# A change to a kernel

A Trainium2 kernel in raw Bass. Each change is traced through the code before it is run; then its result is given, and at the end why.

## The inputs

From the reference program:

~~~python
D_MODEL = 1024
BATCH = 1
SEQ = 256
DEPTH = 2
N_MIXERS = 4
EPS = 1e-6
Q_BLOCK = 128
CHUNK = 128
MLA_HEADS = 8
MLA_NOPE = 128
MLA_ROPE = 64
MLA_V = 128
MLA_Q_LORA = 384
MLA_KV_LORA = 256
ROPE_THETA = 10000.0
DIFF_HEADS = 8
DIFF_HD = D_MODEL // (2 * DIFF_HEADS)
MLSTM_HEADS = 8
MLSTM_QK = D_MODEL // 2 // MLSTM_HEADS
MLSTM_V = D_MODEL // MLSTM_HEADS
RET_HEADS = D_MODEL // 256
RET_QK = 256
RET_V = 2 * D_MODEL // RET_HEADS
FFN_HIDDEN = 2816
CONV_W = 3
DEPTH_2 = 1
HEAD_DIM = 64
MOBA_HEADS = 8
MOBA_BLOCK = 256
MOBA_TOPK = 3
DSA_HEADS = 8
DSA_MAX_TOPK = 256
IDX_HEADS = 8
IDX_DIM = 64
N_GROUPS = 4
EXPERTS_PER_GROUP = 8
N_EXPERTS = N_GROUPS * EXPERTS_PER_GROUP
EXPERT_TOPK = 2
EXPERT_FF = 512
DISPATCH_BLOCK = 256
Q_CHUNK = 128
RMS_EPS = 1e-6
NEG = -1e30
MOBA_WIDTH = MOBA_HEADS * HEAD_DIM
DSA_WIDTH = DSA_HEADS * HEAD_DIM
IDX_SCALE = (IDX_HEADS * IDX_DIM) ** -0.5
IN_COLS = sum(IN_SIZES)
SPLIT_POINTS = tuple(int(v) for v in np.cumsum(IN_SIZES)[:-1])
def setup_inputs(seed=0):
    out = dict(first_inputs(seed))
    for name, value in second_inputs(seed + 1).items():
        if name != "x":
            out[name + "_2"] = value
    return out
def setup_inputs(seed=0):
    import zlib
    import numpy as np
    out = dict(_drawn_inputs(seed))
    spreads = {}
    factors = {'ffn_conv_b': 3.262,
     'diff_subln_g': 3.859,
     'g_mix_2': 4.96,
     'g_ffn_2': 4.033,
     'b_group_2': 8.0,
     'b_expert_2': 8.0,
     'g_final_2': 2.836}
    for name, (base, spread) in spreads.items():
        noise = np.random.default_rng([zlib.crc32(name.encode()), seed]).standard_normal(out[name].shape)
        drawn = base * np.exp(spread * noise) if base else spread * noise
        out[name] = __import__('jax').numpy.asarray(drawn.astype(out[name].dtype))
    for name, factor in factors.items():
        out[name] = (out[name] * factor).astype(out[name].dtype)
    return out
~~~

## The kernel

This version passes the check below. Parts that the changes do not touch are left out, as marked.

~~~python
from contextlib import ExitStack
import numpy as np
import concourse.bass as bass
from concourse import mybir
F32 = mybir.dt.float32
F32R = mybir.dt.float32r
I32 = mybir.dt.int32
ALU = mybir.AluOpType
ACT = mybir.ActivationFunctionType
AX = mybir.AxisListType.X
P = 128
S = 256
NT = S // P
D = 1024
KT = D // P
EPS = 1e-6
NEG = -1e30
QL, KVL = 384, 256
MH, MN, MR = 8, 128, 64
# ... lines 20 to 22 left out
HD_SCALE = float(HD) ** -0.5
F = 2816
FT = F // P
# ... lines 26 to 41 left out
C_ID, C_TRI, C_ONE, C_IOTA = 0, 128, 256, 384
# ... lines 43 to 65 left out
STAGES = {"mla_att": (MH, 1), "diff_att": (DH, 2), "hyb_att": (8, 2)}
QKV = ["q0", "k0", "q1", "k1", "q2", "v0", "k2", "v1", "q3", "v2", "k3", "v3"]
GATES = {1: [0, 1], 2: [2], 3: [3], 4: [4], 5: [5], 6: [6], 7: [7]}
def plan():
    G, A, BANK, TURN = {}, {}, [], []
# ... lines 71 to 78 left out
    def groups(name, n, banks=None):
        G[name] = len(BANK)
        for x in range(n):
            one(banks and banks[x])
# ... lines 83 to 95 left out
        steps, two = STAGES[name]
# ... lines 97 to 122 left out
            groups("par", 3, [4, 5, 6])
        elif s == 6:
            groups("mla_o", 4, [4, 5, 6, 7])
# ... lines 126 to 128 left out
    groups("x2", 4, [0, 1, 2, 3])
    groups("diff_q", 5, [4, 5, 6, 7, 2])
    def diff_beside(s):
        if s in (6, 8, 10):
            groups(f"diff_t{s // 2 - 3}", 1, [2])
        if s in (0, 4):
            groups(f"diff_v{s // 4}", 2, [4, 5])
        elif s in (1, 3, 5):
            groups(f"diff_q{s}", 1, [6])
        elif s == 7:
# ... lines 139 to 145 stand in the diff
    groups("caus", 1, [3])
    def hyb_beside(s):
        if s == 0:
            groups("vb", 2, [2, 4])
# ... lines 150 to 168 left out
def build(nc, A, cst, out):
    G, A_, BANK, TURNS, W = plan()
    ctx = ExitStack()
    with ctx:
        def sb(name, shape, dt=F32):
            return ctx.enter_context(nc.sbuf_tensor(name, shape, dt))
        def sem(name):
            return ctx.enter_context(nc.semaphore(name))
        bank = [ctx.enter_context(nc.psum_tensor(f"bank{b}", [P, 512], F32)) for b in range(8)]
        with nc.sbuf_tensor("raw", [P, RING, PIECE], F32) as raw, \
                nc.sbuf_tensor("parts", [P, PARTS, 2, PIECE], F32R) as both:
            high, low = both[:, :, 0, :], both[:, :, 1, :]
        ring = sb("ring", [P, 3 * RING, HALF])
        cs = sb("cs", [P, C_END])
        prow = sb("prow", [P, 5, P])
# ... lines 184 to 189 stand in the diff
        h = sb("h", [P, NT, D])
        xn = sb("xn", [P, NT, D])
        with nc.sbuf_tensor("xh", [P, KT, S], F32R) as xh, nc.sbuf_tensor("xl", [P, KT, S], F32R) as xl:
            pass
        xspare = sb("xspare", [P, 2 * HALF])
        hh, hl = sb("hh", [P, 4, S], F32R), sb("hl", [P, 4, S], F32R)
        st = sb("st", [P, 64])
# ... lines 197 to 199 left out
        def view(at, n):
            return room[:, at:at + n]
# ... lines 202 to 217 left out
        def duo(x, j, t, k0=0, n=S):
            i = (2 * x + j) % 6
            at = S * t + k0
# ... lines 221 to 223 left out
        cq, ckv = (xh[:, 0:3], xl[:, 0:3]), (xh[:, 3:5], xl[:, 3:5])
        qaT, kaT = r3(view(0, 1024), b=S), r3(view(1024, 1024), b=S)
        qbT, kbT = r3(view(2048, 1024), b=S), r3(view(3072, 1024), b=S)
# ... lines 227 to 232 stand in the diff
        diag = r3(view(7168, NT * P), b=P)
        scale_row = lamp[:, :, :].rearrange("p a b -> p (a b)")
# ... lines 235 to 257 left out
        bank_full = [sem(f"bank_full{b}") for b in range(8)]
        bank_moved = [sem(f"bank_moved{b}") for b in range(8)]
        arrived, second_half = [sem(f"arrived{c}") for c in range(SLOTS)], [sem(f"second_half{x}") for x in range(3)]
        slots_used = sem("slots_used")
        piece_here = [sem(f"piece_here{b}") for b in range(RING)]
        high_ready, low_ready, pieces_used = sem("high_ready"), sem("low_ready"), sem("pieces_used")
        x_high = sem("x_high")
        gpre_here, gpost_here = sem("gpre_here"), sem("gpost_here")
        s_const, s_tables, s_rows, s_x, s_gains, s_mla = (
            sem(n) for n in ("s_const", "s_tables", "s_rows", "s_x", "s_gains", "s_mla"))
# ... lines 268 to 274 stand in the diff
        pair_squares, logged = sem("pair_squares"), sem("logged")
        o_ready, scored, diag_ready = sem("o_ready"), sem("scored"), sem("diag_ready")
        rectified, gate_scaled = sem("rectified"), sem("gate_scaled")
        lam_dots, lam_exps = sem("lam_dots"), sem("lam_exps")
        up_full, centre, conv_done = sem("up_full"), sem("centre"), sem("conv_done")
        conv_step, g_squared, g_inner, tanhed, g_half, hid_high, hid_ready = (
            sem(n) for n in ("conv_step", "g_squared", "g_inner", "tanhed", "g_half", "hid_high", "hid_ready"))
        params_set, ffn_full = sem("params_set"), sem("ffn_full")
        rows_scaled, row_scale, maxima, logits_exp, mask_ready, flag_ready = (
            sem(n) for n in ("rows_scaled", "row_scale", "maxima", "logits_exp", "mask_ready", "flag_ready"))
        sel_ready, xg_full, xg_ready, h1_full, h3_full, silu_ready, hidden_ready = (
            sem(n) for n in ("sel_ready", "xg_full", "xg_ready", "h1_full", "h3_full", "silu_ready", "hidden_ready"))
        hidT_full, hidT_ready, selT_full, selT_ready, y_full, y_high, y_low, pos_step, moe_full = (
            sem(n) for n in ("hidT_full", "hidT_ready", "selT_full", "selT_ready", "y_full", "y_high", "y_low",
                             "pos_step", "moe_full"))
# ... lines 290 to 295 stand in the diff
            eng.wait_ge(bank_moved[BANK[g]], TURNS[g] + 1)
        tail = [(W["end"] - RING + x) % RING for x in range(RING)]
# ... lines 298 to 312 left out
        ident = cs[:, C_ID:C_ID + P]
# ... lines 314 to 323 left out
        HALVES = [(t, q) for q in range(2) for t in range(NT)]
        block = ctx.enter_context(nc.Block())
        @block.sync
        def _(sp):
            def load(p, moves, turn=0):
                if p >= RING:
                    sp.wait_ge(low_ready, p - RING + 1 + TURN * turn)
                for dst, src in moves:
                    sp.dma_start(dst, src).then_inc(piece_here[p % RING], 16)
# ... lines 333 to 339 left out
                    p += 1
            def rows_on(dst, src):
# ... lines 342 to 348 stand in the diff
                    sp.wait_ge(h_ready, 2 * n)
                for g in range(G["mla_down"], G["mla_down"] + 4) if n == 0 else ():
                    moved(sp, g)
                sp.dma_start(gpost[:, :], src.partition_broadcast(P)).then_inc(gpost_here, 16)
            for t in range(NT):
                sp.dma_start(h[:, t, :], A["x"][0, t * P:t * P + P, :]).then_inc(s_x, 16)
            sp.dma_start(cs[:, C_ID:C_ID + P], cst[:, C_ID:C_ID + P]).then_inc(s_const, 16)
# ... lines 356 to 359 left out
            sp.dma_start(cs[:, P:], cst[:, P:]).then_inc(s_tables, 16)
            sp.dma_start(gpost[:, 0:QL], A["mla_q_norm_g"][0].partition_broadcast(P)).then_inc(s_mla, 16)
            sp.dma_start(gpost[:, QL:QL + KVL], A["mla_kv_norm_g"][0].partition_broadcast(P)).then_inc(s_mla, 16)
# ... lines 363 to 365 left out
            for l in range(2):
                for w in range(2):
                    rows_on(prow[44 * w:44 * w + 44, 2 * l, :], A["ffn_conv_w"][l, w])
# ... lines 369 to 375 stand in the diff
            sp.dma_start(br[:, 0:NG], A["b_group_2"][0].partition_broadcast(P)).then_inc(s_gains, 16)
            sp.dma_start(br[:, NG:], A["b_expert_2"][0].partition_broadcast(P)).then_inc(s_gains, 16)
            sp.dma_start(wr[:, :, 0:NG], A["w_group_2"][0].rearrange("(p k) n -> p k n", p=P)).then_inc(s_gains, 16)
            sp.dma_start(wr[:, :, NG:], A["w_expert_2"][0].rearrange("(p k) n -> p k n", p=P)).then_inc(s_gains, 16)
# ... lines 380 to 389 left out
            def ffn(l, behind):
# ... lines 391 to 401 left out
                        ffn_up(b + 9 + 3 * s, l, 8 * i + (7 + 2 * s), i)
                        ffn_down(b + 10 + 3 * s, l, 4 * i + (2 + s), i)
# ... lines 404 to 410 stand in the diff
                n = int(name[1])
                if name[0] == "v":
                    piece = (4 * (n % 2), 4, 2048 + 512 * (n // 2), 512)
                else:
# ... lines 415 to 425 stand in the diff
            weights(W["qi"], w_in, [(0, 3, 3072, 584), (3, 3, 3072, 584), (6, 2, 3072, 584)])
            for name, at in [("qa", 0), ("ka", 512), ("va", 1024), ("qb", 1536), ("kb", 2048), ("vb", 2560)]:
                weights(W[name], w_in[:, at:at + 512], two)
            pre_gains(5, A["g_ffn_2"][0])
# ... lines 430 to 514 left out
        def _(pe):
            owed = [0]
            def behind(ins):
                if owed[0]:
                    ins.then_inc(pieces_used, owed[0])
                owed[0] = 0
            def begin(g):
                if TURNS[g]:
                    pe.wait_ge(bank_moved[BANK[g]], TURNS[g])
                return bank[BANK[g]]
            def end(ins, g):
                ins.then_inc(bank_full[BANK[g]], 1)
            def product(out_, a, b, start, stop):
                first = pe.matmul(out_, a[0], b[0], start=start, stop=False)
                pe.matmul(out_, a[0], b[1], start=False, stop=False)
                return first, pe.matmul(out_, a[1], b[0], start=False, stop=stop)
            def transposes(g, blocks):
                b = begin(g)
                at = 0
                for n, src in enumerate(blocks):
                    rows, cols = src.shape[0], src.shape[1]
                    ins = pe.transpose(b[0:cols, at:at + rows], src, ident[0:rows, 0:rows])
                    if n == 0 and len(blocks) > 1:
                        behind(ins)
                    at += rows
                end(ins, g)
            def x_transposed(name, site):
                for q in range(2):
                    for t in range(NT):
                        pe.wait_ge(xn_ready, 4 * site + 2 * q + t + 1)
# ... lines 545 to 560 stand in the diff
                k_all = k_all or sum(k_counts)
                k0 = k_from
                for n, ks in enumerate(k_counts):
# ... lines 564 to 566 left out
                    for ct in sorted(cols, key=lambda ct: group[ct]):
                        c, t = ct
                        at = sum(widths[:c])
                        if k0 == 0:
                            begin(group[ct])
                        for k in range(ks):
                            k_tile(k0 + k)
                            first, ins = product(bank[BANK[group[ct]]][:, 0:widths[c]],
# ... lines 575 to 582 left out
            def by_feature(g, ws, x, kt):
                b = begin(g)
                for n, w in enumerate(ws):
                    for k in range(kt):
                        k_tile(k)
                        first, ins = product(b[:, n * S:n * S + S], [y[:, k] for y in w], [y[:, k, :] for y in x],
# ... lines 589 to 680 left out
            def keys_values(n, p):
# ... lines 682 to 686 left out
                for t in range(NT):
                    b = begin(g + 2 + t)
                    for k in range(2):
                        _, ins = product(b[:, :].rearrange("p (h d) -> p h d", d=MN),
# ... lines 691 to 707 left out
            def mla_beside(s):
# ... lines 709 to 712 left out
                    keys_values(1, W["up"] + 5)
# ... lines 714 to 723 stand in the diff
                return ({0: [G["mla_q0"], G["mla_qrt0"], *range(G["mla_kv0"], G["mla_kv0"] + 4)],
# ... lines 725 to 733 left out
            def ffn(l):
                b = W[f"ffn{l}"]
                n0 = l * FT
                def up(p, j, turn=0):
                    pe.wait_ge(low_ready, p + 1 + TURN * turn)
                    w = [y[:, p % PARTS, :].rearrange("p (k a n) -> p k a n", a=2, n=P) for y in (high, low)]
                    for a in range(2):
                        for k in range(KT):
                            k_tile(k)
                            first, ins = product(bank[j % 4][:, a * S:a * S + S], [y[:, k, a, :] for y in w],
                                                 [y[:, k, :] for y in X], k == 0, k == KT - 1)
                            behind(first)
                    ins.then_inc(up_full, 1)
                    owed[0] += 1
# ... lines 748 to 764 stand in the diff
                for m in range(1, 3):
# ... lines 766 to 768 left out
                with pe.Fori(0, 2) as i:
                    for s in range(4):
                        up(b + 8 + 3 * s, 6 + 2 * s, i)
                        up(b + 9 + 3 * s, 7 + 2 * s, i)
# ... lines 773 to 782 stand in the diff
                by_feature(g, [[y[:, :, P * x:P * x + P] for y in w] for x in range(2)], X, KT)
# ... lines 784 to 810 left out
            square_out("diff_o", W["diff_wo"], X, 2, 1)
            outputs_transposed(3)
# ... lines 813 to 822 stand in the diff
                for t in range(NT):
# ... lines 824 to 846 left out
            for hd in range(8):
                b = begin(G["index"] + hd)
                at = 64 * (hd % 2)
# ... lines 850 to 941 left out
            for m in range(4):
                moved(pe, G["pb"] + m)
                by_token(G["hyb_o"], W["wout"] + m, ((xh[:, 4:8], xl[:, 4:8]), (hh, hl))[m // 2], [2], [512, 512],
                         lambda c, t: 2 * t + c, 2 * m, KT, x_from=4 * (m // 2))
            pe.wait_ge(s_gains, 16 * 5)
# ... lines 947 to 953 stand in the diff
                    if k % 4 == 0:
                        moved(pe, (G["x5b"] if t else G["x5"]) + k // 4)
                    ins = pe.matmul(b[:, 0:NG + NE], xT[:, k, t * P:t * P + P], wr[:, k, :], start=k == 0, stop=k == KT - 1)
# ... lines 957 to 1070 left out
        def _(act):
            ready = [0]
            def high_of(p, n=PIECE, turn=0):
# ... lines 1074 to 1076 left out
                act.activation(high[:, p % PARTS, 0:n], raw[:, p % RING, 0:n], ACT.Copy).then_inc(high_ready, 1)
            def split(last):
                while ready[0] <= min(last, W["end"] - 1):
                    high_of(ready[0], WIDTH[ready[0]])
                    ready[0] += 1
# ... lines 1082 to 1095 stand in the diff
            loads = [0]
            def load_table(func):
                loads[0] += 1
                act.activation(eps_t[:, loads[0]:loads[0] + 1], eps_t[:, 0:1], func)
            def copy(g, dst, src, func=ACT.Copy, scale=1.0):
                full(act, g)
                act.activation(dst, src, func, scale=scale).then_inc(bank_moved[BANK[g]], 1)
            def high_part(g, dst, src, scale=1.0):
                full(act, g)
                act.activation(dst, src, ACT.Copy, scale=scale).then_inc(x_high, 1)
            def high_tiles(name, order, n, first=0, scale=1.0, tiles=None):
                for x, (t, q) in list(enumerate(order))[tiles or slice(None)]:
# ... lines 1108 to 1123 stand in the diff
            def ffn_banks(l):
                return [(4 + n, lambda e, n=n: e.wait_ge(ffn_full, 4 * l + n + 1)) for n in range(4)]
# ... lines 1126 to 1228 left out
            def ffn(l):
                b = W[f"ffn{l}"]
                n0 = l * FT
# ... lines 1232 to 1236 left out
                with act.Fori(0, 2) as i:
                    for s in range(4):
                        for x in range(2):
# ... lines 1240 to 1245 left out
                            else:
                                highs = [lambda: high_of(p + 2, turn=i), lambda: None]
# ... lines 1248 to 1259 stand in the diff
                copy(g, view(512 * int(name[1]) + 2048 * (name[0] == "k"), 512), bank[BANK[g]][:, :],
                     scale=HD_SCALE if name[0] == "k" else 1.0)
# ... lines 1262 to 1277 left out
            def head_out(g, hd, b):
                if hd % 2:
                    full(act, g)
                    for x in range(4):
                        at = 2 * (hd - 1) + x
# ... lines 1283 to 1286 left out
                    act.activation(r, ss_o[:, 2 * hd - 2:2 * hd + 2], ACT.Ln, bias=eps_t[:, 0:1],
                                   scale=1.0 / P).then_inc(logged, 1)
                    act.wait_ge(logged, hd // 2 + 1)
                    act.activation(r, r, ACT.Exp, scale=-0.5).then_inc(guessed, 1)
            attention("diff_att", True, head_out, diff_beside)
            load_table(ACT.Abs_reciprocal_sqrt)
            split(W["diff_wo"] + 5)
# ... lines 1294 to 1304 stand in the diff
            split(W["qa"] + 3)
            copy(G["row"], scale_row, bank[BANK[G["row"]]][:, 0:S])
            for t in range(NT):
                tiles(G["qi_t"] + t, qiT, t, 4)
# ... lines 1309 to 1325 left out
            steps = STAGES["hyb_att"][0]
            sc, tr, ou = A_["hyb_att"]
            for s in range(steps + 3):
                c = s % 2
                split(W["vb"] + (used[s - 1] if s else 0) + 3)
                if s < steps:
                    act.wait_ge(neg_max, heads_done[0] + s + 1)
                    for j in range(2):
                        for t in range(NT):
                            act.activation(duo(s, j, t), sc_sb[:, c, j, t, :], ACT.Exp, bias=att[:, 1, c, j, t:t + 1],
                                           scale=-1.0, accum_out=att[:, 2, c, j, t:t + 1]).then_inc(exped, 1)
# ... lines 1337 to 1411 left out
        def _(dve):
            steps = [0]
            def link(ins):
                steps[0] += 1
                ins.then_inc(vec, 1)
                dve.wait_ge(vec, steps[0])
            def refined(dst, src, width=D, n=2):
                v2, a = ([st[:, at + x:at + x + 1] for x in range(n)] for at in (32, 48))
                y = [dst[:, x:x + 1] for x in range(n)]
                for x in range(n):
                    ins = dve.tensor_scalar(v2[x], src[:, x:x + 1], -0.5 / width, -0.5 * EPS, ALU.mult, ALU.add)
                link(ins)
                guesses[0] += 1
                dve.wait_ge(guessed, guesses[0])
                for x in range(n):
                    ins = dve.tensor_scalar(a[x], y[x], y[x], v2[x], ALU.mult, ALU.mult)
                link(ins)
                for x in range(n):
                    ins = dve.tensor_scalar(y[x], a[x], 1.5, y[x], ALU.add, ALU.mult)
                link(ins)
            guesses = [0]
            def spread(ap, *shape):
                return ap.unsqueeze(len(ap.shape)).to_broadcast([P, *shape])
            def blocks(ap, n):
                return ap[:, 0:n * P].rearrange("p (a b) -> p a b", b=P)
            x_parts = [0]
            def low_part(g, low_, high_, src, scale=None):
                x_parts[0] += 1
                dve.wait_ge(x_high, x_parts[0])
# ... lines 1441 to 1444 left out
                ins.then_inc(bank_moved[BANK[g]], 1)
            def low_tiles(name, order, n, first=0, scale=None):
                for i, (t, q) in enumerate(order):
# ... lines 1448 to 1497 stand in the diff
                    moved(dve, rotations[-2])
                return rt[:, len(rotations) % 2]
            def rope(g, t, nh, moves, off=0):
# ... lines 1501 to 1503 left out
                src = x.rearrange("p (h two d) -> p h two d", two=2, d=32)
                t2 = swapped[:, 0:nh * HD].rearrange("p (h two d) -> p h two d", two=2, d=32)
                cb = cos[:, t, :].unsqueeze(1).to_broadcast([P, nh, HD])
                scale = st[:, 28 + t:29 + t]
# ... lines 1508 to 1519 left out
            def rotated_queries(n):
# ... lines 1521 to 1524 left out
                src = bank[BANK[g]][:, 0:2 * P]
# ... lines 1526 to 1613 left out
            def mla_beside(s):
                if s in (0, 1):
                    rotated_queries(s + 2)
                elif s == 4:
                    for l in range(2):
                        g = G["par"] + l
                        full(dve, g)
                        dve.tensor_copy(convT[:, l].rearrange("p a b c -> p (a b c)"),
# ... lines 1622 to 1632 stand in the diff
                for a in range(2):
                    ins = dve.scalar_tensor_tensor(x[a][:, 1:S], u[a][:, 0:S - 1], par(0, a), x[a][:, 1:S],
                                                   ALU.mult, ALU.add)
# ... lines 1636 to 1647 left out
                dve.scalar_tensor_tensor(hh[:, b, :], u[0], 0.5, x[1], ALU.mult, ALU.mult).then_inc(hid_high, 1)
                dve.wait_ge(hid_high, n + 1)
                dve.tensor_tensor(hl[:, b, :], u[1], hh[:, b, :], ALU.subtract).then_inc(hid_ready, 1)
            def ffn(l):
                for j in range(6):
                    tile(l * FT + j, j % 4, lambda w, a: convT[:, l, w, a, j:j + 1])
                with dve.Fori(0, 2) as i:
                    dve.tensor_copy(cpar[:, :, :, :], convT[:, l, :, :, bass.ds(8 * i + 6, 8)]).then_inc(params_set, 1)
                    dve.wait_ge(params_set, i + (2 * l + 1))
                    for x in range(8):
# ... lines 1658 to 1664 stand in the diff
            lp = scratch[:, 0:2 * HD].rearrange("p (a d) -> p a d", a=2)
            link(dve.tensor_tensor(lp, lv[:, :, 0, :], lv[:, :, 1, :], ALU.mult))
            dve.tensor_reduce(st[:, 10:12], lp, AX, ALU.add).then_inc(lam_dots, 1)
# ... lines 1668 to 1686 left out
            def diff_beside(s):
                if s in (5, 7, 9, 11):
                    outputs_scaled((s - 5) // 2)
                elif s in (6, 8, 10):
# ... lines 1691 to 1701 stand in the diff
            ins.then_inc(diag_ready, 1)
# ... lines 1703 to 1800 left out
            for m in range(4):
# ... lines 1802 to 1807 left out
                dve.tensor_tensor(x, x, tanh_of[0][:, 512 * m:512 * m + 512], ALU.add).then_inc(gate_scaled, 1)
                hi, lo = (y[m // 2][:, 2 * (m % 2):2 * (m % 2) + 2, :].rearrange("p a b -> p (a b)") for y in mixed)
                low_part(g, lo, hi, x, 0.5)
            for t in range(NT):
                for hf in range(2):
                    g = G["hyb_o"] + 2 * t + hf
                    full(dve, g)
                    x = h[:, t, 512 * hf:512 * hf + 512]
                    dve.tensor_tensor(x, x, bank[BANK[g]][:, :], ALU.add).then_inc(bank_moved[BANK[g]], 1)
# ... lines 1817 to 1823 stand in the diff
            dve.memset(two_of, 3e38)
            dve.tensor_scalar(w4, cs[:, C_IOTA:C_IOTA + NG], -1.0, float(NG), ALU.mult, ALU.add)
            dve.wait_ge(h_squares, 2 * 5 + 2)
            refined(st[:, 16:18], st[:, 0:2])
            dve.tensor_copy(st[:, 22:24], st[:, 16:18]).then_inc(row_scale, 1)
            for t in range(NT):
                g = G["router1"] if t else G["router"]
                full(dve, g)
                dve.scalar_tensor_tensor(lg[:, t, :], bank[BANK[g]][:, 0:NG + NE], st[:, 16 + t:17 + t], br[:, :],
                                         ALU.mult, ALU.add).then_inc(bank_moved[BANK[g]], 1)
# ... lines 1834 to 1960 left out
~~~

## The check

Each version is built for the chip and then run in the instruction-level simulator with its race detector on. The run must end, and the outputs must be finite and agree with the reference within bounds. A version can fail by a data race, a semaphore race, a deadlock, NaN or inf, wrong values, a read of memory that it has not written, or a refusal by the build. The simulator fills memory that was never written with NaN and refuses most reads of bytes that still belong to an earlier tile.

## Change 1, to the kernel above

~~~diff
--- before.py
+++ after.py
@@ -139,7 +139,10 @@
             groups("diff_o", 4, [4, 5, 6, 7])
     attention("diff_att", diff_beside, ([0, 1, 7], 2, 3), paired=True)
     groups("diff_t3", 1, [2])
-    for name, n in [("x3", 4), ("x4", 4), ("qi", 4), ("row", 1), ("qa", 2), ("qi_t", 2),
+    groups("x3", 4)
+    groups("x4", 4, [0, 1, 2, 3])
+    groups("qi", 4, [0, 1, 2, 3])
+    for name, n in [("row", 1), ("qa", 2), ("qi_t", 2),
                     ("ki_t", 1), ("ka", 2), ("qa_t", 2), ("index", 8), ("va", 2), ("ka_t", 2), ("qb", 2), ("kb", 2),
                     ("qb_t", 2)]:
         groups(name, n)
@@ -184,6 +187,7 @@
         subT = sb("subT", [P, 1])
         convT = sb("convT", [P, 2, 4, 2, FT])
         gpre, gpost = sb("gpre", [P, D]), sb("gpost", [P, D])
+        gcol = sb("gcol", [P, 4 * KT])
         wr = sb("wr", [P, KT, NG + NE])
         br = sb("br", [P, NG + NE])
         lamp = sb("lamp", [P, 4, HD])
@@ -227,6 +231,7 @@
         va, vb = r3(view(6144, 1024), b=512), r3(view(7168, 1024), b=512)
         qiT, kiT = qrT, krT
         score = sb("score", [P, NT, S])
+        spread_r = score[:, :, 0:P]
         selm = r3(prow[:, 0:4, :].rearrange("p a b -> p (a b)"), b=S)
         work = [score[:, :, :], selm]
         tanh_of = [view(4096, 2048), view(0, 2048)]
@@ -268,7 +273,7 @@
         vec = sem("vec")
         h_ready, h_squares = sem("h_ready"), sem("h_squares")
         eps_set, sums_ready, guessed = sem("eps_set"), sem("sums_ready"), sem("guessed")
-        xn_ready, scales_ready = sem("xn_ready"), sem("scales_ready")
+        xn_ready, scales_ready, spread_ready = sem("xn_ready"), sem("scales_ready"), sem("spread_ready")
         down_squares = sem("down_squares")
         post_squares = sem("post_squares")
         neg_max, exped, probs = sem("neg_max"), sem("exped"), sem("probs")
@@ -290,6 +295,8 @@
         last_added, last_squares, last_sums, gained = (
             sem(n) for n in ("last_added", "last_squares", "last_sums", "gained"))
         out_ready, stored = [sem(f"out_ready{t}") for t in range(NT)], sem("stored")
+        def gain_of(site, k):
+            return gcol[:, KT * (site - 1) + k:KT * (site - 1) + k + 1]
         def full(eng, g):
             eng.wait_ge(bank_full[BANK[g]], TURNS[g] + 1)
         def moved(eng, g):
@@ -342,7 +349,7 @@
                 sp.dma_start(dst, src.rearrange("(r m) -> r m", m=P)).then_inc(s_rows, 16)
             def pre_gains(n, src):
                 if n:
-                    sp.wait_ge(xn_ready, 4 * n)
+                    sp.wait_ge(xn_ready, 4)
                 sp.dma_start(gpre[:, :], src.partition_broadcast(P)).then_inc(gpre_here, 16)
             def post_gains(n, src):
                 if n:
@@ -369,7 +376,8 @@
                 rows_on(prow[0:44, 1 + 2 * l, :], A["ffn_conv_w"][l, 2])
                 rows_on(prow[44:88, 1 + 2 * l, :], A["ffn_conv_b"][l])
             rows_on(prow[0:1, 4, :], A["diff_subln_g"][0])
-            pre_gains(1, A["norm_g"][0, 2])
+            for x, src in enumerate((A["norm_g"][0, 2], A["norm_g"][1, 0], A["norm_g"][1, 2], A["g_mix_2"][0])):
+                rows_on(prow[1 + KT * x:1 + KT * x + KT, 4, :], src)
             post_gains(0, A["norm_g"][0, 1])
             sp.dma_start(lamp[:, :, :].rearrange("p a b -> p (a b)"),
                          A["diff_lambda"][0].rearrange("a b -> (a b)").partition_broadcast(P)).then_inc(s_gains, 16)
@@ -404,7 +412,6 @@
                 ffn_down(b + 32, l, 10)
             square(W["mla_wo"], A["mla_w_o"][0])
             def behind0():
-                pre_gains(2, A["norm_g"][1, 0])
                 post_gains(1, A["norm_g"][0, 3])
             ffn(0, behind0)
             for x, name in enumerate(QKV):
@@ -415,11 +422,9 @@
                     piece = (0, 8, 1024 * (name[0] == "k") + 256 * n, 256)
                 weights(W["qkv"] + x, A["diff_w_qkv"][0], [piece])
                 if x == 4:
-                    pre_gains(3, A["norm_g"][1, 2])
                     post_gains(2, A["norm_g"][1, 1])
             square(W["diff_wo"], A["diff_w_o"][0])
             def behind1():
-                pre_gains(4, A["g_mix_2"][0])
                 post_gains(3, A["norm_g"][1, 3])
             ffn(1, behind1)
             w_in = A["w_in_2"][0]
@@ -545,16 +550,34 @@
                         transposes(G[name] + 2 * q + t, [xn[:, t, P * k:P * k + P] for k in range(4 * q, 4 * q + 4)])
                 for t in range(NT):
                     moved(pe, G[name] + t)
-                late.extend([G[name] + 2, G[name] + 3])
+                late.extend([(4, G[name] + 2), (4, G[name] + 3)])
+            def h_transposed(name, site, scaled):
+                b = [begin(G[name] + q) for q in range(4)]
+                for t in range(NT):
+                    if scaled:
+                        pe.wait_ge(spread_ready, 2 * (site - 1) + t + 1)
+                    else:
+                        pe.wait_ge(h_ready, 2 * (site - 1) + t + 1)
+                    for k in range(KT):
+                        at = S * (k % 2) + P * t
+                        dst, src = b[k // 2][:, at:at + P], h[:, t, P * k:P * k + P]
+                        if scaled:
+                            ins = pe.matmul(dst, src, spread_r[:, t], start=True, stop=True)
+                        else:
+                            ins = pe.transpose(dst, src, ident)
+                        if t == 0 and k == 0:
+                            behind(ins)
+                        if t and k % 2:
+                            end(ins, G[name] + k // 2)
+                late.extend([(2 * q, G[name] + q) for q in range(4)])
             def keep_clock(n, b, x=xh):
                 for _ in range(n):
                     pe.matmul(b[:, :], x[:, 0, 0:P], x[:, 0:2, :], start=True, stop=True)
-            WAIT = 32
+            WAIT = 16
             late = []
             def k_tile(k):
-                if k == 4:
-                    while late:
-                        moved(pe, late.pop(0))
+                while late and late[0][0] <= k:
+                    moved(pe, late.pop(0)[1])
             def by_token(g0, p0, x, k_counts, widths, order=None, k_from=0, k_all=None, x_from=0):
                 cols = [(c, t) for c in range(len(widths)) for t in range(NT)]
                 group = {ct: g0 + (order(*ct) if order else n) for n, ct in enumerate(cols)}
@@ -714,10 +737,10 @@
                 elif s == 3:
                     rotated_queries(3)
                 elif s == 4:
-                    pe.wait_ge(s_rows, 9 * 16)
+                    pe.wait_ge(s_rows, 13 * 16)
                     for l in range(2):
                         transposes(G["par"] + l, [prow[0:88, 2 * l, :], prow[0:88, 1 + 2 * l, :]])
-                    transposes(G["par"] + 2, [prow[0:1, 4, :]])
+                    transposes(G["par"] + 2, [prow[0:1 + 4 * KT, 4, :]])
                 elif s in (6, 8, 10):
                     mla_out(s // 2 - 3)
             def mla_ready(s):
@@ -748,17 +771,19 @@
                 def down(p, j, n, turn=0, start=False, stop=False):
                     pe.wait_ge(low_ready, p + 1 + TURN * turn)
                     w = parts(p, 2, D)
-                    for x in range(2):
-                        pe.wait_ge(hid_ready, n + (n0 + 1 + x))
-                        for t in range(NT):
-                            for hf in range(2):
-                                first, ins = product(bank[4 + 2 * t + hf][:, :],
-                                                     [y[:, (j + x) % 4, t * P:t * P + P] for y in (hh, hl)],
-                                                     [y[:, x, 512 * hf:512 * hf + 512] for y in w],
-                                                     start and x == 0, stop and x == 1)
-                                behind(first)
-                                if stop and x == 1:
-                                    ins.then_inc(ffn_full, 1)
+                    each = [(x, t, hf) for x in range(2) for t in range(NT) for hf in range(2)]
+                    if stop:
+                        each = [(x, t, hf) for t in range(NT) for x in range(2) for hf in range(2)]
+                    for i, (x, t, hf) in enumerate(each):
+                        if not any(x == y for y, _, _ in each[:i]):
+                            pe.wait_ge(hid_ready, n + (n0 + 1 + x))
+                        first, ins = product(bank[4 + 2 * t + hf][:, :],
+                                             [y[:, (j + x) % 4, t * P:t * P + P] for y in (hh, hl)],
+                                             [y[:, x, 512 * hf:512 * hf + 512] for y in w],
+                                             start and x == 0, stop and x == 1)
+                        behind(first)
+                        if stop and x == 1:
+                            ins.then_inc(ffn_full, 1)
                     owed[0] += 1
                 up(b, 0)
                 up(b + 1, 1)
@@ -773,10 +798,10 @@
                         down(b + 10 + 3 * s, 4 + 2 * s, 8 * i + (4 + 2 * s), i)
                 down(b + 32, FT - 2, FT - 2, stop=True)
             keep_clock(WAIT, begin(G["x1"]))
-            x_transposed("x1", 1)
+            h_transposed("x1", 1, True)
             ffn(0)
             keep_clock(WAIT, bank[3])
-            x_transposed("x2", 2)
+            h_transposed("x2", 2, True)
             def two_heads(g, p):
                 pe.wait_ge(low_ready, p + 1)
                 w = parts(p, KT, 256)
@@ -813,10 +838,10 @@
             moved(pe, G["diff_t3"])
             square_out("diff_o", W["diff_wo"], X, 3, 1)
             keep_clock(WAIT, begin(G["x3"]))
-            x_transposed("x3", 3)
+            h_transposed("x3", 3, True)
             ffn(1)
-            keep_clock(WAIT, bank[3])
-            x_transposed("x4", 4)
+            keep_clock(WAIT // 4, bank[3])
+            h_transposed("x4", 4, False)
             def columns(name):
                 by_token(G[name], W[name], X, [4, 4], [512])
             def rotated(name):
@@ -947,7 +972,7 @@
             pe.wait_ge(s_tables, 16)
             for t in range(NT):
                 for q in range(2):
-                    pe.wait_ge(xn_ready, 4 * 5 + 2 * t + q + 1)
+                    pe.wait_ge(xn_ready, 4 + 2 * t + q + 1)
                     transposes((G["x5b"] if t else G["x5"]) + q, [xn[:, t, P * k:P * k + P] for k in range(4 * q, 4 * q + 4)])
                 b = begin(G["router1"] if t else G["router"])
                 for k in range(KT):
@@ -1082,14 +1107,19 @@
             def squares(dst, src, junk, done, scale=1.0):
                 act.activation(junk, src, ACT.Square, scale=scale, accum_out=dst).then_inc(done, 1)
             def h_sums(site, dst=16, junk=None):
+                by_tile = 0 < site < 4
                 for t in range(NT):
                     if site == 0:
                         act.wait_ge(s_x, 32)
                     else:
                         act.wait_ge(h_ready, 2 * (site - 1) + t + 1)
                     squares(st[:, t:t + 1], h[:, t, :], xn[:, t, :] if junk is None else view(junk + D * t, D), h_squares)
-                act.wait_ge(h_squares, 2 * site + 2)
-                guess(st[:, dst:dst + 2], st[:, 0:2], D)
+                    if by_tile:
+                        act.wait_ge(h_squares, 2 * site + t + 1)
+                        guess(st[:, 28 + t:29 + t], st[:, t:t + 1], D)
+                if not by_tile:
+                    act.wait_ge(h_squares, 2 * site + 2)
+                    guess(st[:, dst:dst + 2], st[:, 0:2], D)
             def guess(dst, sums, width):
                 act.activation(dst, sums, ACT.Abs_reciprocal_sqrt, bias=eps_t[:, 0:1],
                                scale=1.0 / width).then_inc(guessed, 1)
@@ -1108,16 +1138,23 @@
                     g = G[name] + x
                     high_part(g, xh[:, first + n * q:first + n * q + n, t * P:t * P + P],
                               bank[BANK[g]][:, 0:n * P].rearrange("p (a b) -> p a b", b=P), scale)
+            def high_chunks(name, site):
+                for k in range(KT):
+                    g = G[name] + k // 2
+                    full(act, g)
+                    act.activation(xh[:, k, :], bank[BANK[g]][:, S * (k % 2):S * (k % 2) + S], ACT.Copy,
+                                   scale=gain_of(site, k)).then_inc(x_high, 1)
             def tiles(g, dst, t, n, scale=1.0):
                 copy(g, dst[:, 0:n, t * P:t * P + P], bank[BANK[g]][:, 0:n * P].rearrange("p (a b) -> p a b", b=P), scale=scale)
             def out_sums(banks):
                 for n, (b, wait) in enumerate(banks):
                     wait(act)
-                    if n == 0:
+                    squares(st[:, 2 + n:3 + n], bank[b][:, :], view(6400 + 512 * n, 512), post_squares)
+                    if n % 2:
+                        t = n // 2
                         outs_done[0] += 1
-                    squares(st[:, 2 + n:3 + n], bank[b][:, :], view(6400 + 512 * n, 512), post_squares)
-                act.wait_ge(sums_ready, outs_done[0])
-                guess(st[:, 16:18], st[:, 18:20], D)
+                        act.wait_ge(sums_ready, outs_done[0])
+                        guess(st[:, 16 + t:17 + t], st[:, 18 + t:19 + t], D)
             outs_done = [0]
             def group_banks(g0):
                 return [(BANK[g0 + n], lambda e, g=g0 + n: full(e, g)) for n in range(4)]
@@ -1248,12 +1285,12 @@
                             tile(8 * i + (n0 + 6 + j), (6 + j) % 4, lambda w, a: cpar[:, w, a, j:j + 1], *highs)
                 ready[0] = b + 3 * FM + 2
             h_sums(1)
-            high_tiles("x1", HALVES, 4)
+            high_chunks("x1", 1)
             ffn(0)
             load_table(ACT.Abs_reciprocal_sqrt)
             out_sums(ffn_banks(0))
             h_sums(2)
-            high_tiles("x2", HALVES, 4)
+            high_chunks("x2", 2)
             act.wait_ge(lam_dots, 1)
             act.activation(st[:, 12:14], st[:, 10:12], ACT.Exp).then_inc(lam_exps, 1)
             def two_heads(g, name):
@@ -1294,11 +1331,11 @@
             outputs_high(3)
             out_sums(group_banks(G["diff_o"]))
             h_sums(3)
-            high_tiles("x3", HALVES, 4)
+            high_chunks("x3", 3)
             ffn(1)
             load_table(ACT.Abs_reciprocal_sqrt)
             out_sums(ffn_banks(1))
-            high_tiles("x4", HALVES, 4)
+            high_chunks("x4", 4)
             h_sums(4, 28, 8448)
             split(W["qi"] + 4)
             act.wait_ge(scales_ready, 2)
@@ -1448,50 +1485,76 @@
                     g = G[name] + i
                     x = [y[:, first + n * q:first + n * q + n, t * P:t * P + P] for y in (xl, xh)]
                     low_part(g, x[0], x[1], blocks(bank[BANK[g]], n), scale)
-            def normed(site, by_rows=False):
+            def low_chunks(name, site):
+                for k in range(KT):
+                    g = G[name] + k // 2
+                    x_parts[0] += 1
+                    dve.wait_ge(x_high, x_parts[0])
+                    ins = dve.scalar_tensor_tensor(xl[:, k, :], bank[BANK[g]][:, S * (k % 2):S * (k % 2) + S],
+                                                   gain_of(site, k), xh[:, k, :], ALU.mult, ALU.subtract)
+                    if k % 2:
+                        ins.then_inc(bank_moved[BANK[g]], 1)
+            def scales(site):
                 dve.wait_ge(h_squares, 2 * site + 2)
-                refined(st[:, 16:18], st[:, 0:2])
-                dve.wait_ge(gpre_here, 16 * (site + 1))
+                refined(st[:, 28:30], st[:, 0:2])
+                dve.tensor_copy(st[:, 30:32], st[:, 28:30]).then_inc(scales_ready, 1)
+            def x_gained(name, site):
+                dve.wait_ge(gpre_here, 16)
                 for t, q in HALVES:
-                    x = slice(512 * q, 512 * q + 512)
-                    if by_rows:
-                        dst = blocks(xn[:, t, x], 4)
-                        src, g = (y.rearrange("p (d k) -> p k d", k=KT)[:, 4 * q:4 * q + 4, :] for y in (h[:, t, :], gpre[:, :]))
-                    else:
-                        dst, src, g = xn[:, t, x], h[:, t, x], gpre[:, x]
-                    dve.scalar_tensor_tensor(dst, src, st[:, 16 + t:17 + t], g, ALU.mult, ALU.mult).then_inc(xn_ready, 1)
-            def x_transposed(name, site):
-                normed(site)
-                low_tiles(name, HALVES, 4)
-            def x_gained(name, site):
-                dve.wait_ge(gpre_here, 16 * (site + 1))
-                for t, q in HALVES:
-                    dve.wait_ge(*((h_ready, 2 * (site - 1) + t + 1) if site else (s_x, 32)))
+                    dve.wait_ge(s_x, 32)
                     x = slice(512 * q, 512 * q + 512)
                     dve.tensor_tensor(xn[:, t, x], h[:, t, x], gpre[:, x], ALU.mult).then_inc(xn_ready, 1)
                 low_tiles(name, HALVES, 4)
-                dve.wait_ge(h_squares, 2 * site + 2)
-                refined(st[:, 28:30], st[:, 0:2])
-                dve.tensor_copy(st[:, 30:32], st[:, 28:30]).then_inc(scales_ready, 1)
-            def post(site, banks, ring_groups):
-                dve.wait_ge(gpost_here, 16 * (site + 1))
-                for n, b in enumerate(banks):
-                    t, hf = divmod(n, 2)
-                    dve.wait_ge(post_squares, 4 * site + n + 1)
-                    ins = dve.tensor_tensor(xn[:, t, 512 * hf:512 * hf + 512], bank[b][:, :],
-                                            gpost[:, 512 * hf:512 * hf + 512], ALU.mult)
+                scales(site)
+            def half_of(t, src):
+                steps[0] += 1
+                dve.tensor_scalar(st[:, 32 + t:33 + t], src, -0.5 / D, -0.5 * EPS, ALU.mult, ALU.add).then_inc(vec, 1)
+            def root_of(t, y):
+                guesses[0] += 1
+                dve.wait_ge(guessed, guesses[0])
+                dve.wait_ge(vec, steps[0])
+                a = st[:, 48 + t:49 + t]
+                link(dve.tensor_scalar(a, y, y, st[:, 32 + t:33 + t], ALU.mult, ALU.mult))
+                link(dve.tensor_scalar(y, a, 1.5, y, ALU.add, ALU.mult))
+            def turned_over(site, banks, ring_groups):
+                def gained_half(t, hf):
+                    b = banks[2 * t + hf]
+                    dve.wait_ge(post_squares, 4 * site + 2 * t + hf + 1)
+                    x = slice(512 * hf, 512 * hf + 512)
+                    ins = dve.tensor_tensor(xn[:, t, x], bank[b][:, :], gpost[:, x], ALU.mult)
                     ins.then_inc(bank_moved[b] if ring_groups else vec, 1)
-                if not ring_groups:
-                    steps[0] += 4
-                sums = st[:, 2:6].rearrange("p (t h) -> p t h", h=2)
-                dve.tensor_tensor(st[:, 18:20], sums[:, :, 0], sums[:, :, 1], ALU.add).then_inc(sums_ready, 1)
-                dve.wait_ge(sums_ready, site + 1)
-                refined(st[:, 16:18], st[:, 18:20])
-                for g in ring_groups or []:
-                    moved(dve, g)
-                for t in range(NT):
+                    if not ring_groups:
+                        steps[0] += 1
+                def summed(t):
+                    dve.wait_ge(post_squares, 4 * site + 2 * t + 2)
+                    dve.tensor_tensor(st[:, 18 + t:19 + t], st[:, 2 + 2 * t:3 + 2 * t], st[:, 3 + 2 * t:4 + 2 * t],
+                                      ALU.add).then_inc(sums_ready, 1)
+                    dve.wait_ge(sums_ready, 2 * site + t + 1)
+                    half_of(t, st[:, 18 + t:19 + t])
+                def residual(t):
+                    root_of(t, st[:, 16 + t:17 + t])
+                    for g in (ring_groups or [])[2 * t:2 * t + 2]:
+                        moved(dve, g)
                     dve.scalar_tensor_tensor(h[:, t, :], xn[:, t, :], st[:, 16 + t:17 + t], h[:, t, :],
                                              ALU.mult, ALU.add).then_inc(h_ready, 1)
+                dve.wait_ge(gpost_here, 16 * (site + 1))
+                gained_half(0, 0)
+                gained_half(0, 1)
+                summed(0)
+                residual(0)
+                gained_half(1, 0)
+                summed(1)
+                gained_half(1, 1)
+                residual(1)
+            def spread_roots(site):
+                for t in range(NT):
+                    dve.wait_ge(h_squares, 2 * site + t + 1)
+                    half_of(t, st[:, t:t + 1])
+                    root_of(t, st[:, 28 + t:29 + t])
+                    dve.tensor_scalar(spread_r[:, t], ident, st[:, 28 + t:29 + t], None, ALU.mult).then_inc(spread_ready, 1)
+            def x_transposed(name, site):
+                spread_roots(site)
+                low_chunks(name, site)
             rotations = []
             def turned():
                 if len(rotations) > 1:
@@ -1622,11 +1685,12 @@
                                         bank[BANK[g]][:, 0:8 * FT]).then_inc(bank_moved[BANK[g]], 1)
                     g = G["par"] + 2
                     full(dve, g)
+                    dve.tensor_copy(gcol[:, :], bank[BANK[g]][:, 1:1 + 4 * KT])
                     dve.tensor_copy(subT[:, :], bank[BANK[g]][:, 0:1]).then_inc(bank_moved[BANK[g]], 1)
             attention("mla_att", output=lambda g, hd, b: low_part(g, xl[:, hd, :], xh[:, hd, :], b[:, 0:S]), beside=mla_beside)
             for g in range(G["par"], G["par"] + 3):
                 moved(dve, g)
-            post(0, [BANK[G["mla_o"] + n] for n in range(4)], range(G["mla_o"], G["mla_o"] + 4))
+            turned_over(0, [BANK[G["mla_o"] + n] for n in range(4)], range(G["mla_o"], G["mla_o"] + 4))
             def tile(n, b, par):
                 x, u = [fbuf[b][a] for a in range(2)], [bank[b][:, a * S:a * S + S] for a in range(2)]
                 dve.wait_ge(centre, 2 * n + 2)
@@ -1658,7 +1722,7 @@
                         tile(8 * i + (l * FT + 6 + x), (6 + x) % 4, lambda w, a: cpar[:, w, a, x:x + 1])
             x_transposed("x1", 1)
             ffn(0)
-            post(1, range(4, 8), None)
+            turned_over(1, range(4, 8), None)
             x_transposed("x2", 2)
             dve.wait_ge(s_gains, 5 * 16)
             lv = lamp[:, :, :].rearrange("p (a b) d -> p a b d", b=2)
@@ -1691,11 +1755,12 @@
                     outputs_low(s // 2 - 3)
             attention("diff_att", lambda s: (dist, 2.0 ** -(s + 1.0)), beside=diff_beside)
             outputs_low(3)
-            post(2, [BANK[G["diff_o"] + n] for n in range(4)], range(G["diff_o"], G["diff_o"] + 4))
+            turned_over(2, [BANK[G["diff_o"] + n] for n in range(4)], range(G["diff_o"], G["diff_o"] + 4))
             x_transposed("x3", 3)
             ffn(1)
-            post(3, range(4, 8), None)
-            x_gained("x4", 4)
+            turned_over(3, range(4, 8), None)
+            low_chunks("x4", 4)
+            scales(4)
             rows = [G["qi"] + 2 * c + t for c in range(2) for t in range(NT)]
             for t in range(NT):
                 ins = dve.tensor_scalar(diag[:, t], ident, st[:, 28 + t:29 + t], None, ALU.mult)
@@ -1817,7 +1882,7 @@
                 moved(dve, G["hyb_o"] + 2 * t)
                 moved(dve, G["hyb_o"] + 2 * t + 1)
                 dve.tensor_copy(st[:, 24:25], h[:, t, 0:1]).then_inc(h_ready, 1)
-                dve.wait_ge(gpre_here, 16 * 6)
+                dve.wait_ge(gpre_here, 32)
                 for q in range(2):
                     src, gain = (y.rearrange("p (d k) -> p k d", k=KT)[:, 4 * q:4 * q + 4, :] for y in (h[:, t, :], gpre[:, :]))
                     dve.tensor_tensor(blocks(xn[:, t, 512 * q:512 * q + 512], 4), src, gain, ALU.mult).then_inc(xn_ready, 1)
~~~

### Trace

1. Hunks in order.
- Plan: `x4` and `qi` are pinned to banks 0-3; `x3` stays default.
- New `gcol` [P, 32] F32 (128 bytes a partition), `spread_r` (a view of `score`), semaphore `spread_ready`, and `gain_of`.
- `pre_gains` waits for 4. The middle loads go, and four `rows_on` fill `prow[1:33, 4, :]`.
- PE: `late` holds (k, group) pairs; `h_transposed` is added; `WAIT` is 16; `s_rows` is 13*16; the transpose has 33 rows; `down` is reordered at stop; sites 1-4 switch; x5 waits `4 + ...`.
- ACT: per-tile guesses in `h_sums` and `out_sums`; `high_chunks`.
- DVE: `low_chunks`, `scales`, `turned_over`, `spread_roots`, the `gcol` copy, and `gpre_here` 32.

2. Gain rows. `rows_on` reshapes 1024 values to (8, 128), so row `1 + 8x + k` holds gain[128k + m]. The destinations are rows 1-8, 9-16, 17-24 and 25-32. The transpose of `prow[0:33, 4, :]` gives bank columns 0-32. `gcol` takes columns 1-32 and `subT` column 0. `gain_of(1, 0)` is column 0 and `gain_of(4, 7)` is column 31, the last. The site order matches the removed loads: norm_g[0,2], [1,0], [1,2], g_mix_2. Row DMAs: 4 + 4 + 1 = 9 before, 13 now, and PE waits for exactly 13*16.

3. Who orders `gcol` for ACT? DVE writes it just before the `subT` copy, whose completion raises `bank_moved`. DVE later runs `moved(dve, g)` for the par groups, then raises `spread_ready`. PE waits on that and ends x1's banks, and ACT waits with `full(act, g)`. The chain is complete.

4. `gpre`. Load 0 gives 16. `x_gained` adds four to `xn_ready`, the last after the final read of `gpre`, so `wait_ge(xn_ready, 4)` protects load 5. DVE then waits for 32. No printed site 1-4 code increments `xn_ready`, so x5's waits are 5, 6, 7, 8 for (t, q), matching the increment order. Other waits on these two semaphores in omitted lines are not visible.

5. Output norm at site 0. ACT squares n=0 and n=1 (`post_squares` 1, 2), then waits `sums_ready` >= 1. DVE waits 1 and 2, multiplies banks 4 and 5, and `summed(0)` waits 2 and raises `sums_ready` to 1. ACT guesses st[16]. `root_of(0)` waits `guessed` and `vec`, `moved` covers the two halves of xn, and `h_ready` becomes 1. ACT squares n=2, 3; DVE waits 3, then 4, and `sums_ready` becomes 2, which ACT's `outs_done` of 2 needs. Site 3: DVE waits 7 and 8, and `outs_done` is also 7 and 8. No cycle.

6. Does the non-ring case cover xn? Each `gained_half` raises `vec` and adds one to `steps`, `half_of` adds one, and `root_of` waits for all of `steps`. For t=1 the order is half, `half_of`, half, root; the wait still covers all three. `gpost` is reloaded only after `h_ready` 2n, past every `gained_half` read of it.

7. Input norm at sites 1-3. ACT waits h_ready 2(site-1)+t+1, squares, waits h_squares 2*site+t+1, and guesses st[28+t]. Site 1 gives h_squares 3, 4 and DVE waits 3, 4. Guess order on ACT is post 0, post 1, h 0, h 1, and DVE consumes it in the same order. The junk output xn[:, t] is written after `residual(t)`, which read it. Site 4 keeps the paired form: h_squares 10, then `refined` of st[28:30], and `scales_ready` 2 (sites 0 and 4), as ACT waits.

8. `spread_r`. DVE writes ident times the root after linked `root_of`. The matmul is `h_block.T @ diag(r)`, giving [feature, token] scaled by token. Both operands are SBUF F32, the output is PSUM F32, and the operands share partitions 0-127. The next site's write to it follows a whole ffn or attention that depends on this product. The printed users of `score` as `work` come later.

9. Banks in `h_transposed`. t=0 writes columns 0-127 and 256-383 of each bank, and t=1 writes 128-255 and 384-511. Each write starts and stops alone. The Trainium skill's PSUM page says `first_mm` clears bits and leaves data, so earlier blocks survive. `end` comes at t=1 and k=1, 3, 5, 7, the last write of each bank.

10. `late` holds (0,g), (2,g+1), (4,g+2), (6,g+3). k=0 waits bank 0's chunks 0 and 1; k=6 waits chunks 6 and 7. `low_chunks` raises `bank_moved` at odd k, after both low parts, and each low part waits on its high part. FFN `up(b, 0)` writes bank 0 after group 0 moved, if that group owns bank 0. x2 does. The allocation of x1, and the default choice for x3, is left out; a different bank order there could matter.

11. x4 in banks 0-3. PE can write t=0 while DVE still reads 6 and 7; 0-3 are distinct from them, and their conv readers finished before `hid_ready` of the final pair. `qi` begins on the same banks after `bank_moved` from x4. The row group may land in 4-7, but PE has by then waited for all x4 groups, which DVE moves after `turned_over(3)`.

12. `down` at stop: the order is (0,0,0), (1,0,0) by x first for t=0, then t=1. The hid_ready wait occurs at the first x=0 and first x=1. Every bank still accumulates x=0 and then x=1, and `ffn_full` rises for banks 4, 5, 6, 7 in order.

13. Same-bank reads. ACT's k=1 copy reads columns 256-511 of bank 0 while DVE, released by `x_high` 1, reads columns 0-255. Nothing orders them. The Trainium skill's PSUM page counts two engines reading one bank and quadrant together as a collision on silicon. There is no byte overlap and no write. Whether the check's detector treats two reads as a conflict is not shown by the printed lines. This stays open as the main risk.

14. WAR on xh: `keep_clock` reads xh before `h_transposed` in PE order, and ACT overwrites xh only after `full`. The high parts use gain as scale, and the low part is bank*gain - high, so the values agree with h*r*gain. At x4 the row scale is applied later through st[28:30], as before.

15. Weighing. Counts, gains, guesses and bank handovers close. The riskiest new access is the pair of reads in step 13. The DVE read of its own chunk is closed by `dve.wait_ge(x_high, x_parts[0])`, but the neighbouring ACT read is not. If the detector counts reads against reads, the failure is B at x1. Otherwise nothing printed breaks. The forecast leans to a pass.

Verdict before the run: it passes the check (chance of passing: 66 in 100).

### Result

The version failed with a data race.

~~~text
PsumBankConflict: PSUM bank conflict (core 0): DVE READ(bank4) and the earlier Activation READ(bank4) both use PSUM bank 4, partitions 0-31, and nothing orders them: the earlier instruction is Activation instruction #96 and engine DVE is only synchronized with Activation instructions through #95.
Prior Instruction I-9261 : ACT Activation wait:S[bank_full4]>=8 out=[dt.float32r@xh_set+256:[[2048, 128], [1, 256]]] in=[dt.float32@bank4_set+256:[[512, 128], [1, 256]], 0, dt.float32@gcol_set+1:[[32, 128], [1, 1]], 0] func=ActivationFunctionType.Copy  update:S[x_high]++1
Current Instruction I-10610 : DVE TensorScalarPtr wait:S[x_high]>=17 out=[dt.float32r@xl_set:[[2048, 128], [1, 256]]] in=[dt.float32@bank4_set:[[512, 128], [1, 256]], dt.float32@gcol_set:[[32, 128], [1, 1]], dt.float32r@xh_set:[[2048, 128], [1, 256]]] op0=AluOpType.mult reverse0=False op1=AluOpType.subtract reverse1=False apply_transpose=False is_tensor_scalar_addr=False is_scalar_tensor_tensor=True is_tensor_tensor_scan=False negate_second_output=False 
~~~

## Trying a fix

Step 13 found this fault. In x1, `x_high` >= 17 releases DVE #I-10610 on chunk 0 of bank 4, while Activation #96 (I-9261) reads chunk 1 at +256. DVE has to wait for both high parts, so chunk 0 needs a count of 18.

~~~diff
--- before.py
+++ after.py
@@ -1490,5 +1490,5 @@
                     g = G[name] + k // 2
                     x_parts[0] += 1
-                    dve.wait_ge(x_high, x_parts[0])
+                    dve.wait_ge(x_high, x_parts[0] + 1 - k % 2)
                     ins = dve.scalar_tensor_tensor(xl[:, k, :], bank[BANK[g]][:, S * (k % 2):S * (k % 2) + S],
                                                    gain_of(site, k), xh[:, k, :], ALU.mult, ALU.subtract)
~~~

Each even chunk now waits for the odd chunk's `x_high` too, so ACT has left the bank before DVE enters, at all four sites. The largest count awaited stays the eighth, and `high_chunks` waits for nothing from DVE in between, so no cycle forms. The first fault may have hidden others: x3's banks rest on left-out lines, `qi` has moved to banks 0-3, and per-tile roots are new. Those counts close in the printed code, so a pass is likelier. Chance of passing: 77 in 100.

The patched version passed the check.

The pass confirms that the ordered pair clears the check and that no other fault shows there; the patched version was not run on a chip. The patch cures the fault in the one loop that all four sites share. It gives up the overlap of DVE's even chunk with ACT's odd chunk in one bank. In the forecast, "`qi` has moved to banks 0-3" guesses at left-out lines: the diff shows only the new pin.

## Why change 1 failed

The rule that decides the case is on the Trainium skill's PSUM page: two engines may not be in one bank and quadrant together, and reads against reads on disjoint columns are included. `high_chunks` and `low_chunks` both use `g = G[name] + k // 2`, so two chunks share a bank.

In the earlier kernel, `high_tiles` had one group per (t, q), with one ACT read whose `x_high` released the DVE read.

A chip would be exposed too. The page measured ScalarE-read against VectorE-read raising `PSUM_COLLISION` with mostly wrong data when the streams overlap. This kernel was not run on a chip.

The trace in hindsight. Step 13 found the two chunks and the missing order, but its bank 0 and count 1 are not those of the run: the message names bank 4 and `x_high` >= 17. It then left the pair open: "Whether the check's detector treats two reads as a conflict is not shown by the printed lines." The printed lines indeed do not describe the detector, but the rule the step had just cited was enough to count against the version. "There is no byte overlap and no write" therefore excused nothing. Step 15 made the forecast depend on the same doubt and leaned to a pass.

A run of `k // 2` for k=0 and 1 beside `dve.wait_ge(x_high, x_parts[0])` was enough to forecast a failure.

Step 12 also gives a wrong order. With t outermost, then x, then hf, the (x, t, hf) tuples begin (0,0,0), (0,0,1), (1,0,0), (1,0,1); the trace skipped the hf trips. Its conclusion about accumulation still holds. Step 10 offers x2 as a case of the handover to FFN `up(b, 0)`, but no `ffn` follows x2; `ffn(0)` follows x1 and `ffn(1)` follows x3. The patched version passed, so neither slip hid a fault that the check finds.

To carry over. When a change packs two pieces into the same quadrants of one PSUM bank and keeps a per-piece handover between two engines, check that something orders one engine's access to the first piece against the other engine's access to the second. Disjoint columns and reads on both sides do not excuse the overlap.
